# A change to a kernel

A Trainium2 kernel in raw Bass. Each change is traced through the code before it is run; then its result is given, and at the end why.

## The inputs

From the reference program:

~~~python
D_MODEL = 1024
BATCH = 1
SEQ = 256
DEPTH = 2
GRID_W = 64
CTX_LEN = 256
N_HEADS = 8
N_KV_HEADS = 2
HEAD_DIM = 64
GROUP = N_HEADS // N_KV_HEADS
WINDOW = 128
BLOCK = 128
ROPE_BASE = 10000.0
ROPE_FREQS = HEAD_DIM // 4
CONF_W = 256
CONF_K = 31
SC_W = 256
SC_K = 3
FN_W = 256
FN_GROUPS = 4
FN_GROUP_W = FN_W // FN_GROUPS
N_BRANCH = 4
Q_W = N_HEADS * HEAD_DIM
KV_W = N_KV_HEADS * HEAD_DIM
IN_SIZES = (Q_W, KV_W, KV_W, 2 * CONF_W, SC_W, SC_W, SC_W, FN_W, N_BRANCH * D_MODEL)
IN_W = Q_W + 2 * KV_W + 2 * CONF_W + 3 * SC_W + FN_W + N_BRANCH * D_MODEL
D_FF = 2816
FFN_K = 3
EPS = 1e-6
NEG_INF = -1e30
kernel_name = "hybrid_parallel_mixer_dit_block"
_drawn_inputs = setup_inputs
def setup_inputs(seed: int = 0) -> dict:
    key = jax.random.key(seed)
    ks = jax.random.split(key, 25)
    D = D_MODEL
    def nrm(k, shape, s):
        return jax.random.normal(k, shape, jnp.float32) * s
    return {
        "x": nrm(ks[0], (BATCH, SEQ, D), 1.0),
        "c": nrm(ks[1], (BATCH, D), 1.0),
        "ctx": nrm(ks[2], (BATCH, CTX_LEN, D), 1.0),
        "c_ctx": nrm(ks[3], (D,), 1.0),
        "w_ada": nrm(ks[4], (DEPTH, D, 6 * D), 0.5 * D ** -0.5),
        "b_ada": nrm(ks[5], (DEPTH, 6 * D), 0.02),
        "g_mix": 1.0 + nrm(ks[6], (DEPTH, D), 0.02),
        "w_in": nrm(ks[7], (DEPTH, D, IN_W), D ** -0.5),
        "attn_sink": nrm(ks[8], (DEPTH, N_HEADS), 1.0),
        "conf_dw_w": nrm(ks[9], (DEPTH, CONF_K, CONF_W), CONF_K ** -0.5),
        "conf_dw_b": nrm(ks[10], (DEPTH, CONF_W), 0.02),
        "conf_ln_g": 1.0 + nrm(ks[11], (DEPTH, CONF_W), 0.02),
        "conf_ln_b": nrm(ks[12], (DEPTH, CONF_W), 0.02),
        "sc_w": nrm(ks[13], (DEPTH, SC_K, SC_W), SC_K ** -0.5),
        "w_br_attn": nrm(ks[14], (DEPTH, Q_W, D), Q_W ** -0.5),
        "w_br_conf": nrm(ks[15], (DEPTH, CONF_W, D), CONF_W ** -0.5),
        "w_br_sconv": nrm(ks[16], (DEPTH, SC_W, D), SC_W ** -0.5),
        "w_br_fourier": nrm(ks[17], (DEPTH, FN_W, D), FN_W ** -0.5),
        "w_out": nrm(ks[18], (DEPTH, D, D), D ** -0.5),
        "g_ffn": 1.0 + nrm(ks[19], (DEPTH, D), 0.02),
        "w_up": nrm(ks[20], (DEPTH, D, 2 * D_FF), D ** -0.5),
        "ffn_dw_w": nrm(ks[21], (DEPTH, FFN_K, D_FF), FFN_K ** -0.5),
        "ffn_dw_b": nrm(ks[22], (DEPTH, D_FF), 0.02),
        "w_down": nrm(ks[23], (DEPTH, D_FF, D), D_FF ** -0.5),
        "g_final": 1.0 + nrm(ks[24], (D,), 0.02),
    }
def setup_inputs(seed=0):
    import zlib
    import numpy as np
    out = dict(_drawn_inputs(seed))
    spreads = {}
    factors = {'ctx': 3.307,
     'g_mix': 4.827,
     'attn_sink': 8.0,
     'conf_dw_b': 64.0,
     'conf_ln_g': 200.0,
     'conf_ln_b': 200.0,
     'g_ffn': 20.199,
     'ffn_dw_b': 29.533,
     'g_final': 23.077}
    for name, (base, spread) in spreads.items():
        noise = np.random.default_rng([zlib.crc32(name.encode()), seed]).standard_normal(out[name].shape)
        drawn = base * np.exp(spread * noise) if base else spread * noise
        out[name] = __import__('jax').numpy.asarray(drawn.astype(out[name].dtype))
    for name, factor in factors.items():
        out[name] = (out[name] * factor).astype(out[name].dtype)
    return out
~~~

## The kernel

This version passes the check below. Parts that the changes do not touch are left out, as marked.

~~~python
from contextlib import ExitStack
import concourse.bass as bass
from concourse import mybir
F32 = mybir.dt.float32
F32R = mybir.dt.float32r
BF16 = mybir.dt.bfloat16
ALU = mybir.AluOpType
ACT = mybir.ActivationFunctionType
AX = mybir.AxisListType
P = 128
D = 1024
DEPTH = 2
SEQ = 256
CTX = 256
KD = D // P
# ... lines 16 to 24 left out
NT = SEQ + CTX
# ... lines 26 to 32 left out
ADA_L = ADA_A + ADA_B
# ... lines 34 to 39 left out
    SIZE += [_tiles] * _count
PER_LAYER = len(SIZE)
DN_LAST = HALF_FF
START_LAST, LEN_LAST = dict(START), dict(LEN)
for _name, _, _ in PHASES:
    START_LAST[_name] = len(SIZE) - PER_LAYER
    LEN_LAST[_name] = DN_LAST if _name in ("dn0", "dn1") else LEN[_name]
    SIZE += [KD if _name in ("dn0", "dn1") else SIZE[START[_name]]] * LEN_LAST[_name]
TOTAL = len(SIZE)
def first_of(layer, name):
    return PER_LAYER + START_LAST[name] if layer else START[name]
def count_of(layer, name):
    return LEN_LAST[name] if layer else LEN[name]
def down_last(n):
    for f in range(2):
        c = n - first_of(1, f"dn{f}")
        if 0 <= c < DN_LAST:
            return DN_LAST * f + c
    return None
FINISH = 2
ADA_START = {2: START["in"] + 1, 3: START["in"] + 9, 4: START["at"] + 5, 5: START["at"] + 13,
             8: START["up0"] + 2, 9: START["up0"] + 10, 6: START["dn0"],
             7: START["up1"], 10: START["up1"] + 8, 11: START["up1"] + 16}
ORDER = sorted(ADA_START, key=ADA_START.get)
FIRST_SLOTS = 6
# ... lines 65 to 70 stand in the diff
REDUCE = {START["in"] + 16 if _g == 2 else ADA_START[_g] + 10 + (4 <= _g < 8) + (_g == 5): _g for _g in ADA_START}
ADA_END = {ADA_START[_g] + 8: _g for _g in ADA_START}
ADA_AT = {ADA_START[_g] + _k: 8 * _g + _k for _g in ADA_START for _k in range(8)}
assert len(ADA_AT) == DEPTH * ADA_L - ADA_A and max(REDUCE) < PER_LAYER - 1
ROPE_AT = [{5: 0, 6: 1, 7: 2, 8: 3, 15: 4}, {8: 0, 9: 1, 10: 2, 11: 3, 15: 4}]
SWAP_AT = [{8: 0, 9: 1, 10: 2, 11: 3, 18: 4}, {8: 0, 9: 1, 10: 2, 11: 3, 20: 4}]
FILLS = []
for _n in range(TOTAL):
    FILLS.append(("w", _n))
    if _n - AHEAD in ADA_AT:
        FILLS.append(("ada", ADA_AT[_n - AHEAD]))
PLACE = {_f: _p for _p, _f in enumerate(FILLS)}
def ada_vectors(a):
    return 2 if a < ADA_L or a % ADA_L < 16 else 1
ADA_STEPS, _s = {}, 0
for _kind, _a in FILLS:
    if _kind == "ada":
        _s += ada_vectors(_a)
        ADA_STEPS[_a] = _s
AT_ORDER = [(0, 0), (0, 1), (1, 0), (1, 1), (0, 2), (2, 0), (2, 1), (1, 2), (3, 0), (3, 1), (2, 2), (3, 2)]
VEC, _at = {}, 0
for _name, _n in [("cc", 2 * KD), ("b_ada", DEPTH * ADA_L), ("g_mix", DEPTH * KD), ("eps", 1), ("one", 1),
                  ("g_ffn", DEPTH * KD), ("g_final", KD), ("sink", DEPTH * N_HEADS), ("conf_w", DEPTH * TAPS), ("conf_b", DEPTH * 2),
                  ("ln_g", DEPTH * 2), ("ln_b", DEPTH * 2), ("sc_w", DEPTH * 2 * SC_K),
                  ("ffn_w", DEPTH * 2 * HALF_FF * 3), ("ffn_b", DEPTH * 2 * HALF_FF)]:
# ... lines 96 to 136 left out
def program(nc, io):
    ctx = ExitStack()
    with ctx:
# ... lines 140 to 155 left out
        ada_sum = place("ada_sum", [2, KD * P])
# ... lines 157 to 182 left out
        csil_wide = at("csil_wide", [KD, 32], F32, t_off + 4 * NT * 2)
        mod = place("mod", [2, ADA_L, 2])
        gsc = place("gsc", [2, 2, KD])
# ... lines 186 to 197 left out
        gate_rows, g_rows = ada_sum[:, 0, :], ada_sum[:, 1, :]
# ... lines 199 to 223 left out
        psB = [ctx.enter_context(nc.psum_tensor(f"psB{b}", [P, 512], F32)) for b in range(4)]
        def reduce_bank(n):
            if n < START["fn"]:
                return psB[0]
            return psB[n % 2 + (2 if START["cf"] <= n < START["out"] else 0)]
        spread_bank = [psB[3], psB[0]]
        out_bank = psB[2]
        last_bank = [psB[2], psB[1]]
        def gate_bank(layer, n):
            return psA[2 * layer + n % 2]
        def mix_bank(layer, n):
            return psB[1] if layer and n % 2 else psB[3]
        def turn_bank(layer, half):
            return psB[0 if layer else half]
# ... lines 238 to 241 left out
        def sem(name):
            return ctx.enter_context(nc.semaphore(name))
        raw_full = [sem(f"raw_full{s}") for s in range(SLOTS)]
        first_in = [sem(f"first_in{c}") for c in range(KD)]
        first_mm, first_row, first_turn, first_mod, wide_zero = map(sem, (
            "first_mm", "first_row", "first_turn", "first_mod", "wide_zero"))
# ... lines 248 to 283 left out
        def V(name, i):
            return vec[:, VEC[name] + i:VEC[name] + i + 1]
        def Vd(name, i):
            return vec[:, bass.ds(VEC[name] + i, 1)]
        def streams(layer):
            return 2 if layer == 0 else 1
        def norm_streams(r):
            return 2 if r < 3 else 1
        def both(ap, T):
            return ap.rearrange("p (s t) -> p s t", s=T // SEQ)
        def branch_sum(layer, o):
            return X[:, o, 0:NT] if layer == 0 else X[:, o, SEQ:NT]
        def f_in(layer, c):
            return X[:, c, 0:NT] if layer == 0 else X[:, c, SEQ:NT]
        def pb(layer, c):
            return X[:, 6 + c, 0:NT] if layer == 0 else X[:, 6 + c, SEQ:NT]
        def f_mid(layer, tb):
            if layer == 0:
                return X[:, 2 + tb, :].rearrange("p (wave n) -> p wave n", wave=2)[:, :, 0:WAVES]
            return X[:, 2 + 2 * tb:4 + 2 * tb, SEQ:SEQ + WAVES]
        def waves(bank):
            return bank[:, 0:2 * WAVES].rearrange("p (wave n) -> p wave n", wave=2)
        def halves(ap, h):
            return ap.rearrange("p (s h n) -> p s h n", h=2, n=P)[:, :, h, :]
        def odd_apart(bank):
            return bank[:, 0:SEQ].rearrange("p (odd n) -> p odd n", odd=2)
        def in_turn(y, c, s):
            return y[:, c, s * SEQ:(s + 1) * SEQ].rearrange("p (n odd) -> p odd n", odd=2)
        def batches(layer):
# ... lines 313 to 318 stand in the diff
            return k if odd == 0 and 0 <= k < count else None
        def halves_at(layer, place, late):
            if layer == 0:
                return [(place - late, half) for half in range(2)] if 0 <= place - late < NB[0] else []
            k, half = divmod(place - late, 2)
            return [(k, half)] if 0 <= k < NB[1] else []
        LATE = [{"turn": 1, "value": 2}, {"turn": 2, "value": 4}]
        PLACES = [18, 19]
        def wide(layer, k):
            return (4 if batches(layer)[k][0] == 0 else 2) * P
        def two_units(layer, y, unit):
            _, qi, t = unit
            if layer:
                return y[:, 3 + t:5 + t, P * qi:P * qi + P]
            return y[:, 4 + t, :].rearrange("p (s n) -> p s n", s=2)[:, :, P * qi:P * qi + P]
        block = ctx.enter_context(nc.Block())
        @block.sync
        def _(sp):
            def slot_free(p, shift=0):
                if p >= SLOTS:
                    item, m = FILLS[p - SLOTS]
                    if item == "w":
                        sp.wait_ge(rest_done, m + 1 + shift)
                    else:
                        sp.wait_ge(ada_acc, ADA_STEPS[m])
# ... lines 344 to 413 left out
        def _(pool):
            pool.memset(csil_wide[:, :, :], 0.0).then_inc(wide_zero, 1)
# ... lines 416 to 421 left out
            for layer in range(DEPTH):
# ... lines 423 to 433 left out
                for c in range(2):
                    w = 3 * (2 * layer + c)
                    u = both(pc[:, c, 0:T], T)
                    for step in range(6):
# ... lines 438 to 442 left out
                        elif step in (0, 1, 3):
                            op = pool.tensor_scalar(part if step else u, cx[:, c, 0:S, tap3:tap3 + SEQ],
                                                    V("sc_w", w + tap3), 0.0, ALU.mult, ALU.add)
                        else:
                            op = pool.tensor_tensor(u, u, part, ALU.add)
# ... lines 448 to 452 left out
                for j in range(CONF_K):
                    w = V("conf_w", TAPS * layer + CONF_K + j)
                    src = glu[:, 1, 0:S, j:j + SEQ]
                    if j == 0:
                        pool.tensor_scalar(dst, src, w, V("conf_b", 2 * layer + 1), ALU.mult, ALU.add)\
# ... lines 458 to 460 left out
                    pool.tensor_scalar(part, src, w, 0.0, ALU.mult, ALU.add).then_inc(tap_pool, 1)
                    pool.wait_ge(tap_pool, c0 + 2 * j + 1)
                    pool.tensor_tensor(dst, dst, part, ALU.add).then_inc(tap_pool, 1)
                def add(n, idx, o, src):
                    pool.wait_ge(evac, n + idx + 1)
                    dst = branch_sum(layer, o)
                    pool.tensor_tensor(dst, dst, src[:, 0:T], ALU.add).then_inc(m_sum, 1)
                for idx in range(LEN["sc"]):
                    add(n0 + START["sc"], idx, idx, gtmp[idx % 2])
                for group in range(4):
                    for half in range(2):
                        add(n0 + START["at"], 3 * group + 2, 2 * group + half, (gtmp if group == 0 else tmp)[half])
                for idx in range(LEN["cf"]):
                    add(n0 + START["cf"], idx, idx, tmp[idx % 2])
# ... lines 475 to 496 left out
                        for c in range(DN_LAST):
                            scale_low(first_of(layer, f"dn{f}") + c + AHEAD + 1)
        @block.tensor
        def _(pe):
            def product(out, st, tile, hi, lo, first, last):
                w0 = w_hi[:, st.slot, tile * P:(tile + 1) * P]
                w1 = w_lo[:, st.slot, tile * P:(tile + 1) * P]
                pe.matmul(out, w0, hi, start=first, stop=False)
                pe.matmul(out, w0, lo, start=False, stop=False)
                return pe.matmul(out, w1, hi, start=False, stop=last)
            def product_high(out, st, tile, hi, first):
                pe.matmul(out, w_hi[:, st.slot, tile * P:(tile + 1) * P], hi, start=first, stop=False)
                pe.matmul(out, w_lo[:, st.slot, tile * P:(tile + 1) * P], hi, start=False, stop=False)
            def product_low(out, st, tile, lo, last):
                return pe.matmul(out, w_hi[:, st.slot, tile * P:(tile + 1) * P], lo, start=False, stop=last)
            def idle(count):
                for _ in range(count):
                    pe.matmul(psA[3][:, 0:256], glu[:, 0, 0, 0:P], glu[:, 1, 0, 0:256], start=True, stop=True)
            def begin(st):
                pe.wait_ge(rest_done, st.up(st.n + 1))
                if st.n >= SLOTS:
                    pe.wait_ge(evac, st.up(st.n - SLOTS + 1 - (DN_LAST if st.n >= first_of(1, "up1") else 0)))
            def from_h(st, T, out):
                for kk in range(KD):
                    mm = product(out, st, kk, h_hi[:, kk, 0:T], h_lo[:, kk, 0:T], kk == 0, kk == KD - 1)
# ... lines 522 to 540 stand in the diff
                vs = ada_vectors(8 * g)
                pe.wait_ge(folded, POS[g] + 1)
                for j in range(4):
                    rows = slice(32 * j, 32 * j + 32)
                    out = bank[rows, 0:2 * KD].rearrange("p (v c) -> p v c", v=2)[:, 0:vs, :]
                    part = ada_part[:, 0:vs, :].rearrange("p v (c j) -> p v c j", j=4)[:, :, :, j]
                    mm = pe.matmul(out, M("fold", 32), part, start=True, stop=True)
                mm.then_inc(reduced, 1)
            def reduce_in_front(st):
                if st.i is None and st.n in REDUCE:
                    pe.wait_ge(evac, st.n - SLOTS + 1)
                    reduce_group(REDUCE[st.n], reduce_bank(st.n))
            def reduction_read(st, late=0):
                if st.i is None and st.n - late in REDUCE:
                    pe.wait_ge(mod_done, POS[REDUCE[st.n - late]] + 1)
            def lead_late(sts, count, hi, lo, ready):
                for st in sts[:-1]:
                    begin(st)
                for at_ in range(count + LAST_LAG):
                    if at_ < count:
                        pe.wait_ge(ready[0], ready[1] + at_ + 1)
                    if at_ == LAST_LAG:
                        begin(sts[-1])
                    for st in sts:
                        kk = at_ - (LAST_LAG if st is sts[-1] else 0)
                        if 0 <= kk < count:
                            mm = product(psA[st.slot][:, 0:hi.shape[-1]], st, kk, hi[:, kk, :], lo[:, kk, :],
# ... lines 568 to 621 left out
            def mean_square(r, s):
                if s:
                    pe.wait_ge(root, normed(r, 0))
                for last, squares in enumerate((sqa, sqb)):
# ... lines 626 to 632 left out
                    for b in range(2 * s, 2 * s + 2):
                        mm = pe.matmul(psB[0][:, b * P:(b + 1) * P], squares[:, b * P:(b + 1) * P], M("mean"),
# ... lines 635 to 642 left out
            def gate_across(o0, o1):
                pe.wait_ge(mod_done, POS[11] + 1)
                for o in range(o0, o1):
                    mm = pe.matmul(psB[1 + o // 4][:, o % 4 * P:(o % 4 + 1) * P],
                                   mod[:, 1, 40 + o, 0:1].to_broadcast([P, P]), M("ident"), start=True, stop=True)
                if o1 == KD:
                    mm.then_inc(gate_wide, 1)
            def norm_stat(r):
                mean_square(r, 0)
                gate_across(6, KD)
                for _ in range(2):
                    pe.matmul(psB[3][:, 0:P], M("ident"), M("ident"), start=True, stop=True)
# ... lines 655 to 657 left out
                    if bank:
                        pe.wait_ge(gate_done, bank)
                    rows_of_x(bank)
            def rows_of_x(bank):
                t, side = divmod(bank, 2)
                for o in range(4):
                    pe.matmul(psB[bank][:, o * P:(o + 1) * P], X[:, 4 * side + o, t * P:(t + 1) * P],
                              M("ident"), start=(o == 0), stop=False, is_transpose=True, skip_group_check=True)
            pe.wait_ge(pads, 1)
            idle(11)
            pe.wait_ge(mats_in, 16)
            for part, squares in enumerate((sqa, tmp[0], sqb)):
                pe.wait_ge(first_sum, 3 + part)
                for b in range(4):
                    mm = pe.matmul(psB[0][:, b * P:(b + 1) * P], squares[:, b * P:(b + 1) * P], M("mean"),
                                   start=(part == 0 and b == 0), stop=(part == 2), skip_group_check=True)
            mm.then_inc(stat, 2)
            pe.wait_ge(csil_done, 1)
            first_product(0)
            pe.wait_ge(inv, 2)
            for b in range(4):
                mm = pe.matmul(spread_bank[b // 2][:, b * P:(b + 1) * P], root_col[:, b:b + 1].to_broadcast([P, P]),
                               M("ident"), start=True, stop=True)
            mm.then_inc(spread, 2)
# ... lines 682 to 688 stand in the diff
                for j in range(FIRST_LEAD):
                    for kk in range(KD):
                        if at_ < FIRST_AT[j] or max(FIRST_AT[j], kk + FIRST_LAG[j]) != at_:
                            continue
                        if j == 0:
                            pe.wait_ge(h_head, 2 * (at_ + 1))
                            if kk == 0:
                                pe.wait_ge(rest_done, 1)
                            if kk == FIRST_TILES:
                                pe.wait_ge(first_low, 1)
                            product_high(psA[0][:, 0:NT], Step(0, 0), kk, h_hi[:, kk, 0:NT], kk == 0)
                            pe.wait_ge(h_rest, 2 * (at_ + 1))
# ... lines 701 to 708 stand in the diff
                        if kk == FIRST_TILES:
                            pe.wait_ge(rest_done, j + 1)
                        mm = product(psA[j][:, 0:NT], Step(j, j), kk, h_hi[:, kk, 0:NT], h_lo[:, kk, 0:NT],
                                     kk == 0, kk == KD - 1)
                        if kk == KD - 1:
                            mm.then_inc(chunk_done, 1)
            for layer in range(DEPTH):
                n0 = layer * PER_LAYER
                T = SEQ * streams(layer)
                fc0 = 4 * layer
                def fourier_channels():
                    if layer == 0:
                        pe.wait_ge(mats_late, 32)
                    pe.wait_ge(evac, n0 + 8)
                    for tb in range(T // P):
                        for c in range(2):
                            mm = pe.matmul(waves(psB[tb]).rearrange("p wave (k g) -> p wave k g", g=4)[:, :, :, 2 * c:2 * c + 2],
                                           f_in(layer, c)[:, tb * P:(tb + 1) * P], M("chan", 132), start=True, stop=True)
                        mm.then_inc(fc_mm, 1)
                def fourier_positions():
                    pe.wait_ge(fc, fc0 + T // P)
                    for s in range(streams(layer)):
                        for c in range(2):
                            for odd in range(2):
                                mid = f_mid(layer, 2 * s + odd)
                                for part in range(2):
                                    mm = pe.matmul(psB[2 * s + c][:, odd * P:(odd + 1) * P],
# ... lines 736 to 741 left out
                for idx in range(AHEAD if layer else FIRST_LEAD, LEN["in"]):
# ... lines 743 to 755 left out
                    if idx == 15:
                        pe.wait_ge(evac, n0 + 14)
                        for b in range(NT // P):
                            mm = pe.transpose(psB[2][:, b * P:(b + 1) * P], tmp[1][:, b * P:(b + 1) * P], M("ident"))
# ... lines 760 to 786 left out
                def turn(k, half):
# ... lines 788 to 790 left out
                    elif k:
# ... lines 792 to 796 left out
                def values(k):
# ... lines 798 to 802 left out
                    for b in range(4):
                        n = P if layer == 0 and b < 2 else 2 * P
                        for half in range(2):
                            if layer:
                                prob = prob_pair[:, 4 * half + b, :]
                            elif b < 2:
# ... lines 809 to 855 left out
                for idx in range(LEN["at"]):
# ... lines 857 to 859 left out
                    if part < 2:
                        if group == 0:
                            pe.wait_ge(sigd, 34 * layer + 17 + part)
                        elif group == 1:
# ... lines 864 to 874 left out
                    else:
# ... lines 876 to 878 left out
                        elif group == 1:
                            pe.wait_ge(ln_xc, 2 * layer + 2)
                        elif group == 2:
# ... lines 882 to 885 left out
                        for half in range(2):
                            for c in range(4):
                                mm = product(psB[2 * (group % 2) + half][:, 0:T], st, 4 * half + c,
                                             y_hi[:, 4 + c, 0:T], y_lo[:, 4 + c, 0:T], c == 0, c == 3)
                        mm.then_inc(chunk_done, 1)
                    if idx == 4:
                        pe.wait_ge(tap, CONF_K * (layer + 1))
                        pe.wait_ge(tap_pool, POOL_STEPS * (layer + 1))
                        for c in range(2):
                            mm = pe.matmul(psB[2][:, 0:T], M("mean"), acc[:, c, 0:T], start=(c == 0), stop=(c == 1))
                        mm.then_inc(ln_mean, 1)
                    if idx == 6:
                        pe.wait_ge(ln_sq, 2 * layer + 2)
                        pe.wait_ge(evac, m0 + 3)
                        for c, sq in enumerate((sqb, sqa)):
                            mm = pe.matmul(psB[0][:, 0:T], M("mean"), sq[:, 0:T], start=(c == 0), stop=(c == 1))
                        mm.then_inc(ln_var, 1)
                for idx in range(LEN["cf"]):
# ... lines 904 to 907 left out
                    merge(st, yc_hi, yc_lo, 2, None, psB[st.n % 2], [(ln_rest, 2 * layer + 2)])
# ... lines 909 to 924 left out
                for f in range(2):
# ... lines 926 to 951 left out
                    def rows_product(st, t, side, last):
                        out, half = psB[2 * t + side][:, :], slice(512 * side, 512 * side + 512)
# ... lines 954 to 988 left out
        def _(act):
            def head(st, tiles):
# ... lines 991 to 1002 left out
                act.activation(w_hi[:, s, 0:tiles * P], raw[:, r, 0:tiles * P], ACT.Copy).then_inc(head_done, 1)
            def size(st, layer, name):
                return SIZE[START[name]] if st.i is not None else SIZE[min(st.n + AHEAD, TOTAL - 1)]
            def early_table(func):
                act.activation(spare[:, 0:1], V("one", 0), func)
# ... lines 1008 to 1025 left out
            def norm_root(r, s):
                act.wait_ge(stat, normed(r, s))
                act.activation(root_col[:, 2 * s:2 * s + 2], psB[0][:, 2 * s * P:(2 * s + 2) * P:P], ACT.Sqrt,
                               bias=V("eps", 0)).then_inc(root, 1)
# ... lines 1030 to 1038 left out
            def norm(layer, which):
                r = 2 * layer + which
                if norm_streams(r) == 1:
                    norm_root(r, 0)
                    act.wait_ge(gate_wide, 1)
                    for side in range(2):
                        act.activation(gate_rows[:, 512 * side:512 * side + 512], psB[1 + side][:, :], ACT.Copy)\
# ... lines 1046 to 1051 left out
                            norm_root(r, 1)
                        shifted_head(layer, which, s, kk)
            def shifted_head(layer, which, s, kk):
                cols = slice(s * SEQ, (s + 1) * SEQ)
                act.wait_ge(ht, 16 * (2 * layer + which) + KD * s + kk + 1)
                act.activation(h_hi[:, kk, cols], tmp[kk % 2][:, cols], ACT.Identity,
                               bias=mod[:, layer, 24 * which + kk, s:s + 1]).then_inc(h_head, 1)
            act.dma_start(vec[:, 0:VEC_EARLY], io["vec"][:, 0:VEC_EARLY]).then_inc(vecs_in, 16)
            act.wait_ge(vecs_in, 16)
            act.activation(csil[:, :, :].rearrange("p k c -> p (k c)"), vec[:, VEC["cc"]:VEC["cc"] + 2 * KD],
                           ACT.Silu)
            act.wait_ge(wide_zero, 1)
            act.activation(csil_wide[:, :, 0:2], vec[:, VEC["cc"]:VEC["cc"] + 2 * KD].rearrange("p (k c) -> p k c", c=2),
                           ACT.Silu).then_inc(csil_done, 1)
            early_table(ACT.Sqrt)
            square_buf = [sqa, tmp[0], tmp[1], sqb, tmp[0], tmp[1], sqb, sig[1]]
            for kk in range(KD):
                if kk % 2 == 0 or kk == 7:
                    act.wait_ge(x_full[kk // 2 + kk // 7], 16)
                if 4 <= kk < 7:
                    act.wait_ge(first_sum, kk - 3)
                act.activation(square_buf[kk][:, 0:NT], X[:, kk, 0:NT], ACT.Square).then_inc(first_sq, 1)
            act.wait_ge(stat, 2)
            act.activation(root_col[:, :], psB[0][:, 0:NT:P], ACT.Sqrt, bias=V("eps", 0)).then_inc(root, 2)
            def first_rows(c):
# ... lines 1077 to 1083 stand in the diff
                    act.wait_ge(first_raw, 16)
                    act.activation(w_hi[:, 0, 0:FIRST_TILES * P], raw[:, 0, 0:FIRST_TILES * P], ACT.Copy)\
                        .then_inc(head_done, 1)
                elif c == 1:
                    act.wait_ge(raw_full[0], 16)
                    act.activation(w_hi[:, 0, FIRST_TILES * P:KD * P], raw[:, 0, FIRST_TILES * P:KD * P], ACT.Copy)\
                        .then_inc(first_head, 1)
                for s in range(2):
                    cols = slice(s * SEQ, (s + 1) * SEQ)
                    act.wait_ge(ht, 2 * c + s + 1)
                    act.activation(h_hi[:, c, cols], tmp[c % 2][:, cols], ACT.Identity,
                                   bias=mod[:, 0, c, s:s + 1]).then_inc(h_head, 1)
                if 1 <= c < FIRST_LEAD:
# ... lines 1097 to 1104 stand in the diff
            for layer in range(DEPTH):
                n0 = layer * PER_LAYER
                T = SEQ * streams(layer)
                if layer:
                    norm(layer, 0)
                for idx in range(LEN["in"]):
                    st = Step(n0 + idx, idx)
                    if st.n:
                        head(st, size(st, layer, "in"))
                    if layer and idx < KD:
                        shifted_head(layer, 0, 1, idx)
                    fc0 = 4 * layer
                    if layer == 0 and idx == 8:
                        act.wait_ge(mats_late, 32)
                        act.wait_ge(band_in, 16)
                        act.activation(band[:, 2, :], M("ident"), ACT.Copy).then_inc(band_done, 1)
                        act.activation(band[:, 0:2, :], acc[:, 0, 0:2 * P].rearrange("p (m n) -> p m n", m=2), ACT.Copy)\
                            .then_inc(band_done, 1)
                    if idx == 11:
                        for tb in range(T // P):
                            act.wait_ge(fc_mm, fc0 + tb + 1)
                            act.activation(f_mid(layer, tb), waves(psB[tb]), ACT.Copy).then_inc(fc, 1)
                    if idx == 13:
                        for j in range(2 * streams(layer)):
                            s, c = divmod(j, 2)
                            act.wait_ge(fn_mm, fc0 + j + 1)
                            act.activation(in_turn(y_hi, c, s), odd_apart(psB[j]), ACT.Copy).then_inc(fn_head, 1)
# ... lines 1132 to 1137 left out
                def query_head(k):
# ... lines 1139 to 1145 left out
                    act.activation(q_hi[:, (b0 + k) % 2, :], q[:, t, q0:q0 + P], ACT.Copy).then_inc(q_head, 1)
                act.wait_ge(rope, 15 * (layer + 1))
                act.activation(k_hi[:, :], k_all[:, :], ACT.Copy).then_inc(k_head, 1)
# ... lines 1149 to 1162 left out
                def share(k):
                    b = b0 + k
                    for half in range(2):
                        act.wait_ge(den, 2 * b + 2)
                        act.activation(prob2[:, half, 0:wide(layer, k)], prob2[:, half, 0:wide(layer, k)], ACT.Copy,
                                       scale=small[:, b % 2, 4, half:half + 1]).then_inc(pn, 1)
                def turned(k, half):
# ... lines 1170 to 1178 left out
                    act.activation(into,
                                   turn_bank(layer, half)[:, 0:n * P].rearrange("p (b n) -> p b n", b=n), ACT.Copy)\
                        .then_inc(pt, 1)
                def attended(k):
                    if k % 2:
                        act.wait_ge(o_mm, b0 + k + 1)
                        act.activation(two_units(layer, y_hi, un[k]), out_bank[:, 0:2 * P].rearrange("p (u n) -> p u n", u=2),
                                       ACT.Copy).then_inc(o_head, 2)
# ... lines 1187 to 1198 left out
                def gate(name, b, place=None):
                    def step(st):
# ... lines 1201 to 1213 left out
                        if name == "fn" and st.idx in (4, 5):
                            c = st.idx - 4
                            act.wait_ge(sc_step, 12 * layer + 6 * (c + 1))
                            act.activation(y_hi[:, 2 + c, 0:T], pc[:, c, 0:T], ACT.Copy).then_inc(sc_head, 1)
# ... lines 1218 to 1220 left out
                def merged_head(o):
                    act.wait_ge(m_sum, 24 * layer + 16 + o + 1)
                    act.activation(mg_hi[:, o, 0:T], branch_sum(layer, o), ACT.Copy, scale=0.5).then_inc(m_head, 1)
# ... lines 1224 to 1228 left out
                for idx in range(LEN["at"]):
# ... lines 1230 to 1237 left out
                    if idx == 7:
                        act.wait_ge(ln_var, layer + 1)
                        act.activation(sqb[:, 0:T], psB[0][:, 0:T], ACT.Sqrt, bias=V("eps", 0),
                                       scale=float(D // CONF_W)).then_inc(ln_root, 1)
                    if idx == 8:
                        for c in range(2):
                            act.wait_ge(ln_n, 2 * layer + c + 1)
                            act.activation(acc[:, c, 0:T], acc[:, c, 0:T], ACT.Silu, bias=V("ln_b", 2 * layer + c),
                                           scale=V("ln_g", 2 * layer + c)).then_inc(ln_silu, 1)
                        for c in range(2):
                            act.wait_ge(ln_silu, 2 * layer + c + 1)
                            act.activation(yc_hi[:, c, 0:T], acc[:, c, 0:T], ACT.Copy).then_inc(ln_head, 1)
# ... lines 1250 to 1276 left out
                for f in range(2):
                    p0 = HALF_FF * (2 * layer + f)
                    past = DN_LAST if layer and f else 0
                    def hidden_head(n, pair, b):
                        act.wait_ge(evac, n)
                        dst = hid_hi[:, bass.ds(pair, 1), 0:T].rearrange("p a t -> p (a t)")
                        act.activation(dst, sig[b][:, 0:T], ACT.Copy).then_inc(hid_head, 1)
# ... lines 1284 to 1302 left out
                    elif f == 0:
# ... lines 1304 to 1307 left out
            for t in range(2):
                for side in range(2):
                    piece = 2 * t + side
                    act.wait_ge(row_full, piece + 1)
                    act.activation((sqa, sqb)[side][:, :], psB[piece][:, :], ACT.Square,
# ... lines 1313 to 1319 left out
            act.activation(y_out[:, 1, 0:512], y_out[:, 1, 0:512], ACT.Copy, scale=row_root[:, 1, 1:2])\
                .then_inc(fin_act, 1)
        @block.vector
        def _(dve):
# ... lines 1324 to 1342 left out
            def ada_step(a):
                p, g, kk = PLACE[("ada", a)], a // 8, a % 8
                dve.wait_ge(raw_full[p % SLOTS], 16 * (p // SLOTS + 1))
                if kk == 0 and POS[g] == 0:
                    dve.wait_ge(first_turn, KD)
                elif kk == 0:
# ... lines 1349 to 1351 left out
                for vv in range(ada_vectors(a)):
                    w, dst, c = raw[:, p % SLOTS, 0:KD * P], ada_sum[:, vv, :], csil[:, kk, vv:vv + 1]
                    if kk == 0:
                        op = dve.tensor_scalar(dst, w, c, None, ALU.mult)
                    else:
                        op = dve.scalar_tensor_tensor(dst, w, c, dst, ALU.mult, ALU.add)
# ... lines 1358 to 1363 left out
            def ada_fold(g, vv):
                op = dve.tensor_reduce(ada_part[:, vv, :], ada_sum[:, vv, :].rearrange("p (b k) -> p b k", k=32),
                                       AX.X, ALU.add, apply_transpose=True)
                if vv == ada_vectors(8 * g) - 1:
                    op.then_inc(folded, 1)
            def read_mod(g, bank):
                dve.wait_ge(reduced, POS[g] + 1)
                layer, c0 = g // 6, KD * (g % 6)
                b = VEC["b_ada"] + KD * g
                vs = ada_vectors(8 * g)
                ps = bank[:, 0:2 * KD].rearrange("p (v c) -> p v c", v=2)
                for vv in range(vs):
                    op = dve.tensor_tensor(mod[:, layer, c0:c0 + KD, vv], ps[:, vv, :], vec[:, b:b + KD], ALU.add)
                op.then_inc(mod_done, 1)
                if g % 6 in (1, 4):
                    dve.wait_ge(mod_done, POS[g] + 1)
                    which = g % 6 // 3
                    gv = VEC["g_mix" if which == 0 else "g_ffn"] + KD * layer
                    for vv in range(2):
                        if vv < vs:
                            op = dve.scalar_tensor_tensor(gsc[:, which, vv, :], mod[:, layer, c0:c0 + KD, vv],
                                                          1.0, vec[:, gv:gv + KD], ALU.add, ALU.mult)
# ... lines 1386 to 1394 left out
            def add_square(count, T):
                r, o = divmod(count, 8)
                if 0 < o < 7:
# ... lines 1398 to 1400 left out
                    dve.tensor_tensor(sqa[:, 0:T], sqa[:, 0:T], sqb[:, 0:T], ALU.add).then_inc(sq_sum, 1)
            def add_stream_square(r, s):
# ... lines 1403 to 1405 left out
                dve.tensor_tensor(sqa[:, cols], sqa[:, cols], sqb[:, cols], ALU.add).then_inc(sq_sum, 1)
            def stream_residual(r, st, s):
# ... lines 1408 to 1413 left out
                dve.scalar_tensor_tensor(X[:, st.idx, cols], bank[:, cols],
                                         mod[:, 0, (16 if r == 1 else 40) + st.idx, s:s + 1],
                                         (x_in if r == 1 else X)[:, st.idx, cols], ALU.mult, ALU.add)\
# ... lines 1417 to 1450 left out
            def scaled(layer, which, s, kk):
                r, cols = 2 * layer + which, slice(s * SEQ, (s + 1) * SEQ)
                if kk >= 2:
                    dve.wait_ge(h_rest, 16 * r + KD * s + kk - 1)
                dve.scalar_tensor_tensor(tmp[kk % 2][:, cols], X[:, kk, cols], gsc[:, which, s, kk:kk + 1],
                                         spread_bank[s][:, cols], ALU.mult, ALU.mult).then_inc(ht, 1)
            def shifted_rest(layer, which, s, kk):
                r, cols = 2 * layer + which, slice(s * SEQ, (s + 1) * SEQ)
                dve.wait_ge(h_head, 16 * r + KD * s + kk + 1)
                dve.scalar_tensor_tensor(h_lo[:, kk, cols], tmp[kk % 2][:, cols], mod[:, layer, 24 * which + kk, s:s + 1],
                                         h_hi[:, kk, cols].bitcast(F32), ALU.add, ALU.subtract).then_inc(h_rest, 1)
            dve.wait_ge(vecs_in, 16)
            first_bias = ada_part[:, 0, 0:KD]
            dve.tensor_scalar(first_bias, vec[:, VEC["b_ada"] + KD:VEC["b_ada"] + 2 * KD], 1.0, None, ALU.add)
            for kk, (into, other) in enumerate(((sqa, tmp[0]), (sqa, tmp[1]), (sqa, sqb))):
                dve.wait_ge(first_sq, kk + 2)
                if kk:
                    dve.wait_ge(first_sum, kk)
                dve.tensor_tensor(into[:, 0:NT], into[:, 0:NT], other[:, 0:NT], ALU.add).then_inc(first_sum, 1)
            for kk, (into, other) in enumerate(((tmp[0], tmp[1]), (sqb, sig[1]))):
                dve.wait_ge(first_sq, 6 + 2 * kk)
                dve.tensor_tensor(into[:, 0:NT], into[:, 0:NT], other[:, 0:NT], ALU.add).then_inc(first_sum, 1)
            dve.wait_ge(root, 2)
            dve.reciprocal(root_col[:, :], root_col[:, :]).then_inc(inv, 2)
# ... lines 1475 to 1482 stand in the diff
                    dve.wait_ge(h_rest, 2 * (c - 1))
                for s in range(2):
                    cols = slice(s * SEQ, (s + 1) * SEQ)
                    dve.scalar_tensor_tensor(tmp[c % 2][:, cols], X[:, c, cols], gsc[:, 0, s, c:c + 1],
                                             spread_bank[s][:, cols], ALU.mult, ALU.mult).then_inc(ht, 1)
                if c == 0:
                    dve.wait_ge(head_done, 1)
                    dve.tensor_tensor(w_lo[:, 0, 0:FIRST_TILES * P], raw[:, 0, 0:FIRST_TILES * P],
                                      w_hi[:, 0, 0:FIRST_TILES * P].bitcast(F32), ALU.subtract).then_inc(rest_done, 1)
                if 2 <= c <= FIRST_LEAD:
                    dve.wait_ge(head_done, c)
                    dve.tensor_tensor(w_lo[:, c - 1, FIRST_TILES * P:KD * P], raw[:, c - 1, FIRST_TILES * P:KD * P],
                                      w_hi[:, c - 1, FIRST_TILES * P:KD * P].bitcast(F32), ALU.subtract)\
                        .then_inc(rest_done, 1)
                for s in range(2):
                    cols = slice(s * SEQ, (s + 1) * SEQ)
                    dve.wait_ge(h_head, 2 * c + s + 1)
                    dve.scalar_tensor_tensor(h_lo[:, c, cols], tmp[c % 2][:, cols], mod[:, 0, c, s:s + 1],
                                             h_hi[:, c, cols].bitcast(F32), ALU.add, ALU.subtract).then_inc(h_rest, 1)
                if 1 <= c < FIRST_LEAD:
                    dve.wait_ge(tiles_high, c)
                    dve.tensor_tensor(w_lo[:, c, 0:FIRST_TILES * P], raw[:, c, 0:FIRST_TILES * P],
                                      w_hi[:, c, 0:FIRST_TILES * P].bitcast(F32), ALU.subtract).then_inc(tiles_low, 1)
            for layer in range(DEPTH):
# ... lines 1507 to 1512 left out
                for idx in range(LEN["in"]):
# ... lines 1514 to 1521 left out
                    if idx == 13:
                        for j in range(2 * S):
                            s, c = divmod(j, 2)
                            dve.wait_ge(fn_head, 4 * layer + j + 1)
                            dve.tensor_tensor(in_turn(y_lo, c, s), odd_apart(psB[j]),
# ... lines 1527 to 1531 left out
                    elif idx < 6:
# ... lines 1533 to 1536 left out
                        dve.tensor_tensor(halves(f_in(layer, c), 0), halves(ps[:, 0:T], 0), upper, ALU.add)
                        dve.tensor_tensor(halves(f_in(layer, c), 1), halves(ps[:, 0:T], 0), upper, ALU.subtract)\
                            .then_inc(evac, 1)
                    elif idx in (6, 8):
                        dve.tensor_copy(pc[:, (idx - 6) // 2, 0:T], ps[:, 0:T]).then_inc(evac, 1)
                    elif idx in (7, 9):
# ... lines 1543 to 1546 left out
                    elif idx in (10, 11):
                        dve.tensor_copy(pb(layer, idx - 10), ps[:, 0:T]).then_inc(evac, 1)
                    elif idx == 12:
                        dve.tensor_copy(k_all[:, :], ps[:, :]).then_inc(evac, 1)
                    elif idx == 13:
                        dve.tensor_copy(tmp[1][:, :], ps[:, :]).then_inc(evac, 1)
                    elif idx in (15, 17):
# ... lines 1554 to 1559 left out
                    if idx == 16:
                        dve.wait_ge(v_mm, layer + 1)
                        dve.tensor_copy(v[:, :, :].rearrange("p b n -> p (b n)"), psB[2][:, :]).then_inc(v_done, 1)
                    if idx in ROPE_AT[layer]:
# ... lines 1564 to 1574 left out
                        dve.tensor_tensor(dst, dst, swap[j], ALU.add).then_inc(rope, 1)
# ... lines 1576 to 1590 left out
                def conv_tap(j):
                    w = V("conf_w", TAPS * layer + j)
                    src, dst = glu[:, 0, 0:S, j:j + SEQ], both(acc[:, 0, 0:T], T)
                    if j == 0:
                        dve.wait_ge(evac, n0 + LEN["in"])
                        op = dve.tensor_scalar(dst, src, w, V("conf_b", 2 * layer), ALU.mult, ALU.add)
                    else:
                        dve.wait_ge(tap, CONF_K * layer + j)
                        op = dve.scalar_tensor_tensor(dst, src, w, dst, ALU.mult, ALU.add)
# ... lines 1600 to 1614 left out
                def weight_sum(k):
# ... lines 1616 to 1618 left out
                    dve.tensor_tensor(sm[:, 4, :], sm[:, 2, :], sm[:, 3, :], ALU.add).then_inc(den, 1)
# ... lines 1620 to 1626 left out
                def branch(name, b, place=None):
                    def step(st):
# ... lines 1629 to 1650 left out
                        ps = (psB[st.n % 2] if b == 3 else mix_bank(layer, st.n))[:, 0:T]
# ... lines 1652 to 1658 left out
                        dve.scalar_tensor_tensor(t, sg, 1.0, ps, ALU.add, ALU.mult).then_inc(evac, 1)
# ... lines 1660 to 1678 left out
                for idx in range(LEN["at"]):
# ... lines 1680 to 1697 left out
                    if part == 2:
                        for half in range(2):
# ... lines 1700 to 1707 left out
                            op = dve.scalar_tensor_tensor(t[:, 0:T], sg[:, 0:T], 1.0,
                                                          psB[2 * (group % 2) + half][:, 0:T], ALU.add, ALU.mult)
                        op.then_inc(evac, 3)
                    if idx == 4:
                        dve.wait_ge(ln_mean, layer + 1)
                        for c in range(2):
                            dve.scalar_tensor_tensor(acc[:, c, 0:T], psB[2][:, 0:T], -float(D // CONF_W),
                                                     acc[:, c, 0:T], ALU.mult, ALU.add).then_inc(ln_xc, 1)
# ... lines 1716 to 1722 left out
                def residual(name, which, r, ada_col):
                    def step(st):
# ... lines 1725 to 1729 left out
                        for s in range(S):
# ... lines 1731 to 1733 left out
                            if st.i is None:
                                dst, src = X[:, st.idx, cols], old[:, st.idx, cols]
                                g = mod[:, layer, ada_col + st.idx, s:s + 1]
                            else:
                                dst = X[:, bass.ds(o, 1), cols].rearrange("p a t -> p (a t)")
                                src = dst
                                g = mod[:, layer, bass.ds(o + ada_col, 1), s:s + 1].rearrange("p a b -> p (a b)")
                            op = dve.scalar_tensor_tensor(dst, bank[:, cols], g, src, ALU.mult, ALU.add)
# ... lines 1742 to 1755 left out
                for f in range(2):
                    p0 = HALF_FF * (2 * layer + f)
                    def lift(st):
# ... lines 1759 to 1764 left out
                        if st.idx % 2 == 0:
# ... lines 1766 to 1769 left out
                            dve.scalar_tensor_tensor(t3[:, :, 1:SEQ], p3[:, :, 0:SEQ - 1], Vd("ffn_w", st.up(w, 6)),
                                                     t3[:, :, 1:SEQ], ALU.mult, ALU.add).then_inc(cv, 1)
                            dve.wait_ge(cv, st.up(c0 + 2, 4))
                            dve.scalar_tensor_tensor(t3[:, :, 0:SEQ - 1], p3[:, :, 1:SEQ],
                                                     Vd("ffn_w", st.up(w + 2, 6)), t3[:, :, 0:SEQ - 1],
                                                     ALU.mult, ALU.add).then_inc(evac, 1)
# ... lines 1776 to 1789 left out
                    elif f == 0:
# ... lines 1791 to 1794 left out
            for t in range(2):
                dve.wait_ge(row_squared, 2 * t + 1)
                if t:
                    dve.tensor_tensor(y_out[:, 1, 0:512], psB[2][:, :], g_rows[:, 0:512], ALU.mult).then_inc(row_scaled, 1)
                dve.tensor_scalar(row_root[:, t, 0:1], row_sum[:, 2 * t:2 * t + 1], 1.0 / D, EPS, ALU.mult, ALU.add)\
# ... lines 1800 to 1804 left out
                for side in range(t, 2):
                    half = slice(512 * side, 512 * side + 512)
                    dve.scalar_tensor_tensor(y_out[:, t, half], psB[2 * t + side][:, :], row_root[:, t, 1:2],
# ... lines 1808 to 1838 left out
def kernel(**inputs):
# ... lines 1840 to 1844 left out
        kk, mm = w.shape
# ... lines 1846 to 1864 left out
    put("b_ada", a["b_ada"].reshape(-1, P).T)
    put("g_mix", a["g_mix"].reshape(-1, P).T)
# ... lines 1867 to 1916 left out
~~~

## The check

Each version is built for the chip and then run in the instruction-level simulator with its race detector on. The run must end, and the outputs must be finite and agree with the reference within bounds. A version can fail by a data race, a semaphore race, a deadlock, NaN or inf, wrong values, a read of memory that it has not written, or a refusal by the build. The simulator fills memory that was never written with NaN and refuses most reads of bytes that still belong to an earlier tile. The race detector takes semaphore waits and drains, with what follows from them, as order. Queue order serves between TensorE's matmuls and transposes, except in the row-tile case below; on another engine it does not order a compute instruction's write after an earlier compute instruction's read, whatever the distance. It also counts as data races, when nothing orders them, two engines on one PSUM bank and 32-partition quadrant, reads included; two matmuls from different row tiles of one tiling mode into one bank and quadrant; and two Pool instructions in which different Q7 cores both read or both write the same 16 partitions, the cores being counted from each operand's start partition. A wait on an engine's compute instruction covers its earlier compute instructions. Most reads of SBUF or PSUM bytes last written under another tensor's name are refused, padding included.

## Change 1, to the kernel above

~~~diff
--- before.py
+++ after.py
@@ -65,6 +65,7 @@
 FIRST_LEAD = AHEAD + 1
 FIRST_LAG = [0, 0, 1, 2]
 FIRST_AT = [0, 1, 2, 3]
+FIRST_TWO = KD - 2
 FIRST_TILES = 2
 LAST_LATE, LAST_LAG = ("dn0", "dn1"), 3
 POS = {_g: _p for _p, _g in enumerate(ORDER)}
@@ -313,6 +314,10 @@
             return [(s, qi, t) for qi in range(2) for t in range(4) for s in range(streams(layer))]
         NB = [len(batches(0)), len(batches(1))]
         B0 = [0, NB[0]]
+        def first_rows_bank(c):
+            return psB[1][:, (c % 2) * 2 * P:(c % 2) * 2 * P + 2 * P]
+        def first_cols_bank(c):
+            return psB[2][:, 4 * (c % 2):4 * (c % 2) + 4]
         def at_place(layer, place, late):
             count, every = NB[layer], 1 + layer
             k, odd = divmod(place - late, every)
@@ -522,19 +527,19 @@
                 return mm
             def first_product(c):
                 pe.wait_ge(first_in[c], 16)
-                if c:
-                    pe.wait_ge(first_row, c)
+                if c >= 2:
+                    pe.wait_ge(first_row, c - 1)
                 for kk in range(KD):
                     j = kk % 4
-                    mm = pe.matmul(psB[1][32 * j:32 * j + 32, 0:2 * P], csil_wide[:, kk, :],
+                    mm = pe.matmul(first_rows_bank(c)[32 * j:32 * j + 32, :], csil_wide[:, kk, :],
                                    ada_first[:, c % FIRST_SLOTS, kk, :], start=(kk < 4), stop=(kk >= 4))
                 mm.then_inc(first_mm, 1)
             def turn_first(c):
                 pe.wait_ge(first_row, c + 1)
-                if c:
-                    pe.wait_ge(first_mod, c)
+                if c >= 2:
+                    pe.wait_ge(first_mod, c - 1)
                 for g in range(2):
-                    mm = pe.matmul(psB[2][:, 2 * g:2 * g + 2], ada_sum[:, c % 2, g * P:(g + 1) * P],
+                    mm = pe.matmul(first_cols_bank(c)[:, 2 * g:2 * g + 2], ada_sum[:, c % 2, g * P:(g + 1) * P],
                                    M("fold", 2), start=True, stop=True)
                 mm.then_inc(first_turn, 1)
             def reduce_group(g, bank):
@@ -682,7 +687,7 @@
             turn_first(0)
             idle(2)
             for at_ in range(KD + max(FIRST_LAG)):
-                if at_ + 1 < KD:
+                if at_ + 1 < FIRST_TWO:
                     first_product(at_ + 1)
                 if at_ == 1:
                     idle(2)
@@ -701,8 +706,13 @@
                             mm = product_low(psA[0][:, 0:NT], Step(0, 0), kk, h_lo[:, kk, 0:NT], kk == KD - 1)
                             if kk == KD - 1:
                                 mm.then_inc(chunk_done, 1)
-                            if at_ + 1 < KD:
+                            if at_ + 1 <= FIRST_TWO:
                                 turn_first(at_ + 1)
+                            if at_ + 2 == FIRST_TWO:
+                                first_product(FIRST_TWO)
+                                first_product(FIRST_TWO + 1)
+                            if at_ + 1 == FIRST_TWO:
+                                turn_first(FIRST_TWO + 1)
                             continue
                         if kk == 0:
                             pe.wait_ge(tiles_low, j)
@@ -1077,7 +1087,7 @@
                 act.wait_ge(first_mm, c + 1)
                 if c >= 2:
                     act.wait_ge(first_turn, c - 1)
-                act.activation(ada_sum[:, c % 2, 0:2 * P], psB[1][:, 0:2 * P], ACT.Copy).then_inc(first_row, 1)
+                act.activation(ada_sum[:, c % 2, 0:2 * P], first_rows_bank(c), ACT.Copy).then_inc(first_row, 1)
             first_rows(0)
             for c in range(KD):
                 if c == 0:
@@ -1097,8 +1107,10 @@
                     act.wait_ge(raw_full[c], 16)
                     act.activation(w_hi[:, c, 0:FIRST_TILES * P], raw[:, c, 0:FIRST_TILES * P], ACT.Copy)\
                         .then_inc(tiles_high, 1)
-                if c + 1 < KD:
+                if c + 1 <= FIRST_TWO:
                     first_rows(c + 1)
+                if c + 1 == FIRST_TWO:
+                    first_rows(FIRST_TWO + 1)
                 if 1 <= c < FIRST_LEAD:
                     act.activation(w_hi[:, c, FIRST_TILES * P:KD * P], raw[:, c, FIRST_TILES * P:KD * P], ACT.Copy)\
                         .then_inc(head_done, 1)
@@ -1475,8 +1487,8 @@
             dve.wait_ge(spread, 2)
             for c in range(KD):
                 dve.wait_ge(first_turn, c + 1)
-                dve.tensor_scalar(mod[:, 0, c, :], psB[2][:, 0:2], V("b_ada", c), None, ALU.add)
-                dve.tensor_scalar(gsc[:, 0, :, c], psB[2][:, 2:4], first_bias[:, c:c + 1], V("g_mix", c),
+                dve.tensor_scalar(mod[:, 0, c, :], first_cols_bank(c)[:, 0:2], V("b_ada", c), None, ALU.add)
+                dve.tensor_scalar(gsc[:, 0, :, c], first_cols_bank(c)[:, 2:4], first_bias[:, c:c + 1], V("g_mix", c),
                                   ALU.add, ALU.mult).then_inc(first_mod, 1)
                 dve.wait_ge(first_mod, c + 1)
                 if c >= 2:
~~~

### Trace

1. The hunks, in order.
   - `FIRST_TWO = KD - 2` is 6.
   - `first_rows_bank(c)` gives psB[1] columns 0:256 or 256:512 by parity. `first_cols_bank(c)` gives psB[2] columns 0:4 or 4:8.
   - `first_product` writes the parity half, and its wait goes from `first_row >= c` to `first_row >= c - 1` (c >= 2). `turn_first` writes the parity columns, and its wait goes from `first_mod >= c` to `c - 1`.
   - The PE loop head issues products only while `at_ + 1 < FIRST_TWO`.
   - In the j == 0 body, turns go up to 6. Products 6 and 7 are issued at at_ = 4, and turn 7 follows turn 6 at at_ = 5.
   - ACT `first_rows` reads the parity half of psB[1].
   - The ACT loop calls rows 1 to 6, then rows 7 right after rows 6.
   - DVE reads the parity columns of psB[2] for `mod` and `gsc`.

2. Shapes and bounds. The rows slice is [128, 256] fp32, and odd parity ends at column 512, the bank's end. `[32 * j:32 * j + 32, :]` gives 32 x 256, equal to the [K, 32] by 256 product. The cols slice is 4 wide, split as 0:2 and 2:4. Each reader uses the same helper with the same c, so the bytes read are those written. No growth in memory.

3. Accumulation bits. In product c, kk = 0..3 start in quadrants 0..3 and kk = 4..7 add. The Trainium skill's PSUM page says that a starting matmul clears bits over the whole bank in its quadrants, but not data. Does product 7's start break product 6's sum? Product 6's last matmuls precede it in the queue and nothing adds to that half later, so its values stay. The same holds for turns, where each matmul is a complete group. Closed.

4. Do the counts still meet? PE issues product 0 before the loop, 1 to 5 at at_ = 0..4, and 6 and 7 at at_ = 4: eight increments of `first_mm`. Turns are 0 before the loop, 1..6 at at_ = 0..5, and 7 at at_ = 5: eight. ACT rows are 0, then 1..6 at c = 0..5, then 7 at c = 5: eight. DVE still runs c = 0..7 with `first_turn >= c + 1`.

5. Is there a cycle near the tail? At at_ = 4 PE needs h_head 10 and h_rest 10, from c = 4. Turn 5 needs first_row 6, which ACT gives at the end of c = 4. Product 6 needs first_row 5 and product 7 needs 6, both present. ACT at c = 5 needs ht 11 and 12, which DVE gives after first_turn 6, that is turn 5. Rows 6 needs first_mm 7 and first_turn 5; rows 7 needs first_mm 8 and first_turn 6. Turn 6 needs first_row 7 and first_mod 5; turn 7 needs first_row 8 and first_mod 6. All are reachable. The refill of `ada_first` slots 0 and 1 for c = 6, 7 lies in lines left out; `first_in[c]` gates each product. No cycle in the printed lines.

6. `ada_sum` rows. Rows 7 overwrites row 1, last read by turn 5. ACT's `act.wait_ge(first_turn, c - 1)` is first_turn >= 6 there, which is turn 5. Rows 6 waits for 5, which is turn 4, the last reader of row 0. Closed.

7. The bank psB[1] on early trips. The halves are disjoint columns, but the check counts PE and ACT on one bank and quadrant as a race. Product 1 has no first_row wait of its own; does it meet the read of rows 0? `turn_first(0)` earlier in the PE queue waited for first_row >= 1, so that read is finished. Product 2, at at_ = 1, follows turn 1, which waited for first_row >= 2. Product 5, at at_ = 4, follows turn 4, with first_row >= 5. Product 6 follows turn 5 with first_row >= 6, and rows 5 is the sixth increment. All of these are ordered by the preceding turn and not by the weakened wait.

8. Product 7 against rows 6. The PE queue at at_ = 4 reads:
   `first_product(FIRST_TWO)`
   `first_product(FIRST_TWO + 1)`
   with no turn between. Product 7 waits for `first_in[7]` and `first_row >= 6`, and rows 6 is the seventh increment. So product 7 may write psB[1][:, 256:512], all four quadrants, before or during the read of rows 6. On ACT, rows 6 waits for `first_mm >= 7`, which product 6 supplies; product 7 supplies the eighth. Does anything else order the two?
   - ACT's earlier waits at c = 5 are ht 11 and 12. Those come from DVE instructions behind first_turn 6, h_rest 8 and first_mod 6. `turn_first(5)` precedes product 6 in the PE queue, so it does not cover product 7.
   - The `first_turn >= 5` wait covers turn 4 only.
   - ACT's wait for first_mm 8 belongs to rows 7 and comes after the read of rows 6.
   - On PE, nothing between product 6 and product 7 waits for a later ACT instruction.
   
   So the TensorE write and the ScalarE read share psB[1] in every quadrant with no order either way. The Trainium skill's PSUM page states that such a pair collides even on disjoint columns of the bank, so the split into halves does not help.

9. psB[2], the same question. Turn 2, at at_ = 1, waits for first_mod >= 1 only. But PE has passed `pe.wait_ge(h_head, 2 * (at_ + 1))` = 4, which rests on ht 4, issued after DVE waited for first_mod 2. Covered. Turn 6, at at_ = 5, is covered likewise by h_head 12 and first_mod 6.
   Turn 7 follows turn 6 directly. It waits for first_row 8 and first_mod 6. DVE at c = 6 starts on `first_turn >= 7`, given by turn 6, and reads psB[2][:, 0:4] while turn 7 may write psB[2][:, 4:8]. The read of c = 6 gives first_mod 7, which turn 7 does not await, and first_row 8 comes from ACT rows 7, which does not depend on DVE c = 6. This is a second unordered pair in one bank, met later.

10. Semaphore form. `first_row`, `first_mm`, `first_turn` and `first_mod` each have a single incrementing engine in the printed lines, in order, so no wait can be met by a different engine's increment.

11. Weighing. Shapes, counts, values and liveness all hold. The paired tail removes the turn that kept the two engines apart on one bank. The first fault met is product 7 writing psB[1] unordered with the ScalarE read of rows 6; the second is turn 7 against the VectorE read of c = 6 in psB[2]. Both are in the wait structure on every schedule, whatever the timing. The forecast is a data race reported as a PSUM bank conflict.

Verdict before the run: it fails with a data race (chance of passing: 4 in 100).

### Result

The version failed with a data race.

~~~text
PsumBankConflict: PSUM bank conflict (core 0): PE WRITE(psB1) and the earlier Activation READ(psB1) both use PSUM bank 5, partitions 0-31, and nothing orders them: the earlier instruction is Activation instruction #40 and engine PE is only synchronized with Activation instructions through #37.
Prior Instruction I-9098 : ACT Activation wait:S[first_turn]>=5 out=[dt.float32@ada_sum_52_set:[[2048, 128], [1, 256]]] in=[dt.float32@psB1_set:[[512, 128], [1, 256]], 0, 1, 0] func=ActivationFunctionType.Copy  update:S[first_row]++1
Current Instruction I-1848 :  PE Matmult wait:S[first_row]>=6 out=[dt.float32@psB1_set+256:[[512, 32], [1, 256]]] in=[dt.float32@ada_first_94_set+2048:[[12288, 128], [1, 256]], dt.float32@csil_wide_72_set:[[256, 128], [1, 32]]] start_tensor_calc=True stop_tensor_calc=False tile_size=(128, 32) tile_position=(0, 0) 
~~~

## Why change 1 failed

Another version passed the same check. Against the failing version:

~~~diff
--- before.py
+++ after.py
@@ -315,9 +315,9 @@
         NB = [len(batches(0)), len(batches(1))]
         B0 = [0, NB[0]]
         def first_rows_bank(c):
-            return psB[1][:, (c % 2) * 2 * P:(c % 2) * 2 * P + 2 * P]
+            return psB[2][:, 2 * P:4 * P] if c > FIRST_TWO else psB[1][:, 0:2 * P]
         def first_cols_bank(c):
-            return psB[2][:, 4 * (c % 2):4 * (c % 2) + 4]
+            return psB[2][:, 4:8] if c > FIRST_TWO else psB[2][:, 0:4]
         def at_place(layer, place, late):
             count, every = NB[layer], 1 + layer
             k, odd = divmod(place - late, every)
@@ -527,21 +527,24 @@
                 return mm
             def first_product(c):
                 pe.wait_ge(first_in[c], 16)
-                if c >= 2:
-                    pe.wait_ge(first_row, c - 1)
+                if c > FIRST_TWO:
+                    pe.wait_ge(first_mod, FIRST_TWO)
+                elif c:
+                    pe.wait_ge(first_row, c)
                 for kk in range(KD):
                     j = kk % 4
                     mm = pe.matmul(first_rows_bank(c)[32 * j:32 * j + 32, :], csil_wide[:, kk, :],
                                    ada_first[:, c % FIRST_SLOTS, kk, :], start=(kk < 4), stop=(kk >= 4))
                 mm.then_inc(first_mm, 1)
             def turn_first(c):
-                pe.wait_ge(first_row, c + 1)
-                if c >= 2:
-                    pe.wait_ge(first_mod, c - 1)
+                pe.wait_ge(first_row, c + 1 if c < FIRST_TWO else KD)
+                if 0 < c <= FIRST_TWO:
+                    pe.wait_ge(first_mod, c)
                 for g in range(2):
                     mm = pe.matmul(first_cols_bank(c)[:, 2 * g:2 * g + 2], ada_sum[:, c % 2, g * P:(g + 1) * P],
                                    M("fold", 2), start=True, stop=True)
-                mm.then_inc(first_turn, 1)
+                if c != FIRST_TWO:
+                    mm.then_inc(first_turn, 1 if c < FIRST_TWO else 2)
             def reduce_group(g, bank):
                 vs = ada_vectors(8 * g)
                 pe.wait_ge(folded, POS[g] + 1)
~~~

The message's `first_row>=6` on a write to `psB1_set+256` is product 7. The prior read, with `first_turn>=5` and `first_row++1`, is rows 6.

At at_ = 4, PE issues `first_product(FIRST_TWO)` and `first_product(FIRST_TWO + 1)` with no turn between them. The change weakened the wait to `pe.wait_ge(first_row, c - 1)`, so product 7 waits for 6, which rows 5 supplies. Rows 6 is the seventh increment. It reads columns 0:256 of psB[1] while product 7 writes 256:512 of the same bank, and nothing orders them. #37 is likely rows 5, with two `h_head` activations between it and #40.

The earlier kernel's wait `pe.wait_ge(first_row, c)` gave product 7 the value 7, so rows 6 was finished.

The repair puts product 7 in psB[2], columns 256:512, and makes it wait for `first_mod` 6, so VectorE's reads up to c = 5 are done. Turn 6 then waits for `first_row` KD, after rows 7 has read psB[2]. This is real ordering and a real bank separation, so it cures the fault.

The deciding rule is one bank and 32-partition quadrant, whatever the columns; the message and the Trainium skill's PSUM page both state it. By that page a chip raises PSUM_COLLISION and may read wrong data if the two overlap in time.

The trace in hindsight. Step 8 decided it: product 7's wait for 6 stops at rows 5, and disjoint halves do not help within one bank. The message names exactly that pair. Step 9's second pair, turn 7 against VectorE's read at c = 6 in psB[2], is real by the code but no message shows it (not run separately). The passing version lacks it: turn 6 increments nothing and turn 7 adds 2 to `first_turn`, so the wait for 7 passes only after both turns. Step 5 left the `ada_first` refill to lines left out; the failing run stops too early to settle the later part, but the passing version runs to its end.

To carry over. When a change double-buffers matmul output in halves of one PSUM bank and loosens the wait by one, check each back-to-back producer pair: the second write must still wait for the other engine's read of the first, unless it goes to another bank or 32-partition quadrant, or that read waits for both writes.
